# Moving some residual and branch additions of the merge and output-projection groups from VectorE onto accumulating DMAs, with the follow-on work rescheduled

A Trainium2 kernel in Tile, reviewed for correctness before it was run.

## The reference

~~~python
import jax, jax.numpy as jnp
from jax import lax
import numpy as np
D_MODEL = 1024
BATCH = 1
SEQ = 1024
DEPTH = 1
CHUNK = 64
RET_HEADS = 4
RET_QK_DIM = 256
RET_V_DIM = 256
RET_QK = RET_HEADS * RET_QK_DIM
RET_V = RET_HEADS * RET_V_DIM
POOL_WINDOWS = (2, 4, 8, 16)
POOL_GROUPS = 4
POOL_GROUP_DIM = 256
POOL_WIDTH = POOL_GROUPS * POOL_GROUP_DIM
N_BRANCH = 2
IN_WIDTH = 2 * RET_QK + 2 * RET_V + POOL_WIDTH + N_BRANCH * D_MODEL
D_FF = 2816
ROPE_BASE = 10000.0
NORM_EPS = 1e-6
FFN_RES_WEIGHT = 0.5
kernel_name = "hybrid_retention_pool_macaron"
def rmsnorm(x, g):
    xf = x.astype(jnp.float32)
    y = xf * lax.rsqrt(jnp.mean(xf * xf, axis=-1, keepdims=True) + NORM_EPS)
    return (y * g.astype(jnp.float32)).astype(x.dtype)
def swiglu_ffn(x, w_in, w_out):
    gate, up = jnp.split(x @ w_in, 2, axis=-1)
    return (jax.nn.silu(gate) * up) @ w_out
def rotary(x):
    s, d = x.shape[1], x.shape[-1]
    half = d // 2
    inv_freq = ROPE_BASE ** (-jnp.arange(half, dtype=jnp.float32) / half)
    ang = jnp.arange(s, dtype=jnp.float32)[:, None] * inv_freq[None, :]
    cos = jnp.cos(ang)[None, :, None, :].astype(x.dtype)
    sin = jnp.sin(ang)[None, :, None, :].astype(x.dtype)
    x1, x2 = x[..., :half], x[..., half:]
    return jnp.concatenate([x1 * cos - x2 * sin, x1 * sin + x2 * cos], axis=-1)
def retention(q, k, v):
    b, s, h, dk = q.shape
    dv = v.shape[-1]
    nc = s // CHUNK
    log_gamma = jnp.log(1.0 - 2.0 ** (-5.0 - jnp.arange(h, dtype=jnp.float32)))
    idx = jnp.arange(CHUNK, dtype=jnp.float32)
    inner_decay = jnp.exp(log_gamma[:, None, None] * jnp.abs(idx[:, None] - idx[None, :]))
    q_decay = jnp.exp(log_gamma[None, :] * (idx[:, None] + 1.0))
    k_decay = jnp.exp(log_gamma[None, :] * (CHUNK - 1.0 - idx[:, None]))
    chunk_decay = jnp.exp(log_gamma * CHUNK)
    qc = q.reshape(b, nc, CHUNK, h, dk)
    kc = k.reshape(b, nc, CHUNK, h, dk)
    vc = v.reshape(b, nc, CHUNK, h, dv)
    scores = jnp.einsum("bnchd,bnshd->bnhcs", qc, kc) * inner_decay[None, None]
    inner = jnp.einsum("bnhcs,bnshe->bnche", scores, vc)
    def step(state, inp):
        q_i, k_i, v_i = inp
        cross = jnp.einsum("bchd,bhde->bche", q_i * q_decay[None, :, :, None], state)
        new_state = state * chunk_decay[None, :, None, None] + jnp.einsum(
            "bchd,bche->bhde", k_i * k_decay[None, :, :, None], v_i)
        return new_state, cross
    state0 = jnp.zeros((b, h, dk, dv), jnp.float32)
    xs = (qc.transpose(1, 0, 2, 3, 4), kc.transpose(1, 0, 2, 3, 4), vc.transpose(1, 0, 2, 3, 4))
    _, cross = lax.scan(step, state0, xs)
    out = inner + cross.transpose(1, 0, 2, 3, 4)
    return out.reshape(b, s, h, dv)
def multiscale_pool(p, w_group, scale):
    b, s, _ = p.shape
    pf = p.astype(jnp.float32).reshape(b, s, POOL_GROUPS, POOL_GROUP_DIM)
    cs = jnp.concatenate([jnp.zeros((b, 1, POOL_GROUPS, POOL_GROUP_DIM), jnp.float32),
                          jnp.cumsum(pf, axis=1)], axis=1)
    t = jnp.arange(s, dtype=jnp.float32)
    outs = []
    for g, w in enumerate(POOL_WINDOWS):
        cs_g = cs[:, :, g]
        shifted = jnp.pad(cs_g[:, : s + 1 - w], ((0, 0), (w - 1, 0), (0, 0)))
        count = jnp.minimum(t + 1.0, float(w))[None, :, None]
        outs.append((cs_g[:, 1:] - shifted) / count - pf[:, :, g])
    pooled = jnp.stack(outs, axis=2)
    mixed = jnp.einsum("bsgc,gcd->bsgd", pooled, w_group.astype(jnp.float32))
    return (mixed.reshape(b, s, POOL_WIDTH) * scale.astype(jnp.float32)).astype(p.dtype)
def setup_inputs(seed: int = 0) -> dict:
    key = jax.random.key(seed)
    ks = jax.random.split(key, 20)
    f32 = jnp.float32
    def nrm(k, shape, fan_in):
        return jax.random.normal(k, shape, f32) * (fan_in ** -0.5)
    def gain(k, shape):
        return 1.0 + 0.02 * jax.random.normal(k, shape, f32)
    return {
        "x": jax.random.normal(ks[0], (BATCH, SEQ, D_MODEL), f32),
        "norm_ffn1": gain(ks[1], (DEPTH, D_MODEL)),
        "ffn1_w_in": nrm(ks[2], (DEPTH, D_MODEL, 2 * D_FF), D_MODEL),
        "ffn1_w_out": nrm(ks[3], (DEPTH, D_FF, D_MODEL), D_FF),
        "norm_mix": gain(ks[4], (DEPTH, D_MODEL)),
        "w_in": nrm(ks[5], (DEPTH, D_MODEL, IN_WIDTH), D_MODEL),
        "gate_bias": 0.02 * jax.random.normal(ks[6], (DEPTH, N_BRANCH, D_MODEL), f32),
        "pool_w": nrm(ks[7], (DEPTH, POOL_GROUPS, POOL_GROUP_DIM, POOL_GROUP_DIM), POOL_GROUP_DIM),
        "pool_scale": gain(ks[8], (DEPTH, POOL_WIDTH)),
        "w_ret_up": nrm(ks[9], (DEPTH, RET_V, D_MODEL), RET_V),
        "w_pool_up": nrm(ks[10], (DEPTH, POOL_WIDTH, D_MODEL), POOL_WIDTH),
        "w_out": nrm(ks[11], (DEPTH, D_MODEL, D_MODEL), D_MODEL),
        "norm_ffn2": gain(ks[12], (DEPTH, D_MODEL)),
        "ffn2_w_in": nrm(ks[13], (DEPTH, D_MODEL, 2 * D_FF), D_MODEL),
        "ffn2_w_out": nrm(ks[14], (DEPTH, D_FF, D_MODEL), D_FF),
        "norm_final": gain(ks[15], (D_MODEL,)),
    }
def reference(x, norm_ffn1, ffn1_w_in, ffn1_w_out, norm_mix, w_in, gate_bias, pool_w,
              pool_scale, w_ret_up, w_pool_up, w_out, norm_ffn2, ffn2_w_in, ffn2_w_out,
              norm_final):
    b, s, _ = x.shape
    split_points = [RET_QK, 2 * RET_QK, 2 * RET_QK + RET_V, 2 * RET_QK + 2 * RET_V,
                    2 * RET_QK + 2 * RET_V + POOL_WIDTH]
    h = x
    for l in range(DEPTH):
        h = h + FFN_RES_WEIGHT * swiglu_ffn(rmsnorm(h, norm_ffn1[l]), ffn1_w_in[l], ffn1_w_out[l])
        u = rmsnorm(h, norm_mix[l])
        proj = u @ w_in[l]
        q, k, v, g_ret, p, gates = jnp.split(proj, split_points, axis=-1)
        q = rotary(q.reshape(b, s, RET_HEADS, RET_QK_DIM))
        k = rotary(k.reshape(b, s, RET_HEADS, RET_QK_DIM)) * (RET_QK_DIM ** -0.5)
        v = v.reshape(b, s, RET_HEADS, RET_V_DIM)
        ret = retention(q.astype(jnp.float32), k.astype(jnp.float32), v.astype(jnp.float32))
        ret = ret * lax.rsqrt(jnp.mean(ret * ret, axis=-1, keepdims=True) + NORM_EPS)
        ret = ret.reshape(b, s, RET_V).astype(proj.dtype) * jax.nn.silu(g_ret)
        pool_out = multiscale_pool(p, pool_w[l], pool_scale[l])
        gate = jax.nn.sigmoid(gates.reshape(b, s, N_BRANCH, D_MODEL) + gate_bias[l])
        merged = gate[:, :, 0] * (ret @ w_ret_up[l]) + gate[:, :, 1] * (pool_out @ w_pool_up[l])
        h = h + merged @ w_out[l]
        h = h + FFN_RES_WEIGHT * swiglu_ffn(rmsnorm(h, norm_ffn2[l]), ffn2_w_in[l], ffn2_w_out[l])
    return rmsnorm(h, norm_final)
_drawn_inputs = setup_inputs
def setup_inputs(seed=0):
    import zlib
    import numpy as np
    out = dict(_drawn_inputs(seed))
    spreads = {}
    factors = {'norm_ffn1': 5.562,
     'norm_mix': 3.919,
     'gate_bias': 8.0,
     'pool_scale': 20.9,
     'norm_ffn2': 21.38,
     'norm_final': 8.187}
    for name, (base, spread) in spreads.items():
        noise = np.random.default_rng([zlib.crc32(name.encode()), seed]).standard_normal(out[name].shape)
        drawn = base * np.exp(spread * noise) if base else spread * noise
        out[name] = __import__('jax').numpy.asarray(drawn.astype(out[name].dtype))
    for name, factor in factors.items():
        out[name] = (out[name] * factor).astype(out[name].dtype)
    return out
~~~

## The kernel before

This version passed the check below.

Parts that the change does not touch are left out, as marked.

~~~python
from collections import deque
from contextlib import ExitStack, contextmanager
from itertools import chain
import numpy as np
import concourse.bass as bass
from concourse import mybir
from concourse._compat import with_exitstack
F32 = mybir.dt.float32
F32R = mybir.dt.float32r
BF16 = mybir.dt.bfloat16
AF = mybir.ActivationFunctionType
ALU = mybir.AluOpType
ADD, SUB, MUL = ALU.add, ALU.subtract, ALU.mult
P = 128
S = 1024
D = 1024
KT = D // P
H = S // 2
DFF = 2816
FT = DFF // P
FH = FT // 2
NH = 4
HD = 256
CHUNK = 64
EPS = 1e-6
V_FFN1, V_MIX, V_FFN2, V_FINAL, V_SCALE, V_B0, V_B1, V_ONE = (i * KT for i in range(8))
NV = 8 * KT
C_ID, C_ONE, C_CNT, C_KDEC, C_EPS = 0, P, 2 * P, 2 * P + 64, 2 * P + 72
NC = 2 * P + 80
SPAN = 2 * P
LOG_DECAY = np.log(1.0 - 2.0 ** (-5.0 - np.arange(NH, dtype=np.float64)))
N_PS, N_SUM, N_IDLE = 6, 2, 6
LINE, APART = 64, 22
N_MV, N_T4, N_RAW, N_WT, N_TL, N_C2 = 28, 9, 4, 5, 4, 8
LOOK = 4
BY_OPERAND = (0, 4, 1, 3, 2, 6, 5)
class Flow:
    def __init__(self):
        self.back, self.rate = deque(), 2
    def run(self, steps):
        ahead = deque()
        for step in chain(steps, [None] * LOOK):
            if step is not None:
                step[0]()
            ahead.append(step)
            if len(ahead) > LOOK:
                done = ahead.popleft()
                if done is not None:
                    done[1]()
                    self.some(self.rate)
    def some(self, n):
        while n and self.back:
            self.back.popleft()()
            n -= 1
    def until(self, ready):
        while not ready():
            self.back.popleft()()
    def add(self, *work):
        self.back.extend(work)
@with_exitstack
def block_kernel(ctx: ExitStack, tc, x, x_tok, x_two, vecs, f1_in, f1_out, w_in, w_v, pool_w, w_ret, w_pool, w_o,
                 f2_in, f2_out, f2_far, g_row, rope, decay, consts, out, out_tok):
    nc = tc.nc
    mm = nc.tensor.matmul
    tt = nc.vector.tensor_tensor
    stt = nc.vector.scalar_tensor_tensor
    act = nc.scalar.activation
    copy = nc.scalar.copy
    soon = tc.high_priority
    flow = Flow()
    cp = ctx.enter_context(tc.tile_pool(name="cp", bufs=1))
    sb = ctx.enter_context(tc.tile_pool(name="sb", bufs=1))
    ps = ctx.enter_context(tc.tile_pool(name="ps", bufs=N_PS, space=bass.MemoryType.PSUM))
    dr = ctx.enter_context(tc.tile_pool(name="dr", bufs=1, space=bass.MemoryType.DRAM))
    def mv(name):
        return sb.tile([P, 2, H], F32R, tag="mv", bufs=N_MV, name=name)
    def wt(name, at=0):
        w = sb.tile([P, S + LINE], F32R, tag="wt", bufs=N_WT, name=name)
        return w[:, at : at + S].rearrange("p (z i c) -> p z i c", z=2, i=4)
    def wide(name):
        return sb.tile([P, S], F32, tag="mv", bufs=N_MV, name=name)
    def raw(name):
        return sb.tile([P, S], F32, tag="raw", bufs=N_RAW, name=name)
    def tl(name):
        return sb.tile([P, S], F32, tag="tl", bufs=N_TL, name=name)
    def t4(name):
        return sb.tile([P, S], F32, tag="t4", bufs=N_T4, name=name)
    def c2(name):
        return sb.tile([P, H], F32, tag="c2", bufs=N_C2, name=name)
    def bank(name):
        return ps.tile([P, H], F32, tag="ps", name=name)
    def sum_bank(name):
        return ps.tile([P, H], F32, tag="sum", bufs=N_SUM, name=name)
    def load(dst, src):
        nc.sync.dma_start(dst, src)
    def eights(name):
        return sb.tile([P, 32], F32, tag="ss", bufs=2, name=name)[:, :8]
    def spill(name, n, width=S):
        return [dr.tile([P, width], F32, tag=f"{name}{i}", name=f"{name}{i}") for i in range(n)]
    def half(t, j):
        return t[:, j * H : (j + 1) * H]
    LO, HI = slice(0, HD), slice(HD, H)
    def half_of(t, j):
        return t[:, (LO, HI)[j]]
    def flat(w, j, n=4):
        return w[:, j, :n].rearrange("p a b -> p (a b)")
    def split(hi, lo, src):
        copy(hi, src)
        tt(lo, src, hi.bitcast(F32), SUB)
    def split_scaled(hi, lo, src, by):
        act(hi, src, AF.Copy, scale=by)
        stt(lo, src, by, hi.bitcast(F32), MUL, SUB)
    def operand(src, name):
        m = mv(name)
        split(m[:, 0], m[:, 1], src)
        return m
    def weights(src, name, at=0):
        w = wt(name, at)
        n = src.shape[-1] // P
        split(flat(w, 0, n), flat(w, 1, n), src)
        return w
    def mm3(dst, w, m, start, stop):
        mm(dst, w[0], m[0], start=start, stop=False, skip_group_check=True)
        mm(dst, w[0], m[1], start=False, stop=False, skip_group_check=True)
        mm(dst, w[1], m[0], start=False, stop=stop, skip_group_check=True)
    def parts(m, at=slice(None)):
        return m[:, 0, at], m[:, 1, at]
    def in_turns(x):
        return x.rearrange("p (o b a) -> p o a b", b=2, a=4)
    def in_row(x):
        return x.rearrange("p (o a b) -> p o a b", b=2, a=4)
    def back(x):
        return x.rearrange("p (o a b) -> p o b a", b=2, a=4)
    def in_lines(x):
        return x.rearrange("p (o b a) -> p o b a", b=2, a=4)
    def moving(m, at=slice(None)):
        return [in_turns(x) for x in parts(m, at)]
    vec = cp.tile([P, NV], F32, name="vec")
    neg = cp.tile([P, NV], F32, name="neg")
    cst = cp.tile([P, NC], F32, name="cst")
    load(vec, vecs)
    warm = cp.tile([P, 1], F32, name="warm")
# ... lines 143 to 145 left out
    cp.tile([P, 8], F32, name="line")
    zero = sb.tile([P, 2 * H], BF16, tag="c2", bufs=N_C2, name="zero")[:, :H]
# ... lines 148 to 153 left out
    ones_r = cp.tile([P, P], F32R, name="ones_r")
    def inverse_root(sums, n, name, eps=None):
        m = sums.shape[-1]
        def st(k):
            return sb.tile([P, 8], F32, tag="st", bufs=10, name=f"{name}{k}")[:, :m]
        v, r0, r1, t = st("v"), st("r0"), st("r1"), st("t")
        for z, e in enumerate(eps or (EPS,)):
            at = slice(z * m // len(eps), (z + 1) * m // len(eps)) if eps else slice(0, m)
            nc.vector.tensor_scalar(v[:, at], sums[:, at], 1.0 / n, e, MUL, ADD)
        act(r0, v, AF.Sqrt)
# ... lines 164 to 166 left out
        r = sb.tile([P, 8], F32, tag="rt", bufs=3, name=f"{name}r")[:, :m]
# ... lines 168 to 175 left out
    def spread(r, name, diagonals=None):
        n = r.shape[-1]
        b = bank(f"{name}b")[:, : n * P]
        r2 = sb.tile([P, 2, 8], F32R, tag="r2", bufs=1, name=f"{name}r2")
        split(r2[:, 0, :n], r2[:, 1, :n], r)
        if diagonals:
            wide_dg = sb.tile([P, S], F32R, tag=diagonals[0], bufs=diagonals[1], name=f"{name}dg")
        for z in range(2):
            if diagonals:
                dg = half(wide_dg, z)[:, : n * P]
            else:
                dg = sb.tile([P, H], F32R, tag="c2", bufs=N_C2, name=f"{name}dg{z}")[:, : n * P]
# ... lines 188 to 195 left out
    class Norm:
# ... lines 197 to 203 left out
        def square(self, mt, tokens, src):
            if self.ssq is None:
                self.ssq = t4(f"{self.name}ssq")
            dst = self.ssq[:, tokens]
# ... lines 208 to 214 left out
    class Next(Norm):
        turns = True
        def __init__(self, name, gain, keep=None):
# ... lines 218 to 220 left out
            self.t3s = set()
        def quarter(self, mt, tokens, tile):
            src = tile[:, tokens]
            self.tiles[mt, tokens.start // H] = src
            if self.keep is not None:
                load(self.keep[mt][:, tokens], src)
            self.square(mt, tokens, src)
        def put(self, n, i, src, by=None):
            m = mv(f"{self.name}{n}{i}")
            self.M[n, i] = m
            if by is None:
                split(m[:, 0], m[:, 1], src)
            else:
                split_scaled(m[:, 0], m[:, 1], src, by)
        def g(self, mt, v=None):
            if self.gain is None:
                return None
            v = vec if v is None else v
            return v[:, self.gain + mt : self.gain + mt + 1]
        def r11(self, i):
# ... lines 241 to 243 left out
        def r22(self, i):
            if self.gain is None:
                return
            R22 = self.tiles[i + 4, 1]
            act(R22, R22, AF.Copy, scale=self.g(i + 4))
        def less(self, dst, a, b, i):
            if self.gain is None:
                tt(dst, a, b, SUB)
            else:
# ... lines 253 to 276 left out
        def t4_(self, i):
            R21, T2 = self.tiles[i + 4, 0], self.tiles[i, 0]
            if self.gain is None:
                tt(R21, R21, T2, SUB)
            else:
                stt(R21, R21, self.g(i + 4), T2, MUL, SUB)
            self.put("T4", i, R21)
        def blocks(self, R, tags, over=False):
# ... lines 285 to 291 left out
            def difference(n, z):
# ... lines 293 to 298 left out
                else:
                    tag, bufs = left[n]
                    if (R, n) not in self.made:
                        self.made[R, n] = sb.tile([P, 2, H], F32R, tag=tag, bufs=bufs, name=f"{self.name}{R}{n}")
                    m, at = self.made[R, n], (LO, HI)[z]
                self.Y[R, n, z] = moving(m, at)
                split(m[:, 0, at], m[:, 1, at], to)
                if z and n == "y4":
                    self.ready.add(R)
            work = []
            for z in range(2):
                work.append(lambda z=z: (sums(z), difference("y1", z)))
                work.append(lambda z=z: difference("y3", z))
                work.append(lambda z=z: (difference("y2", z), difference("y4", z)))
            return work
        def block(self, R, n, z):
# ... lines 315 to 322 left out
        def stats(self, sums=None, between=(), diagonals=None):
            def roots():
                t = sums if sums is not None else token_sums(self.ssq, range(8), self.name)
                self.r_tok = inverse_root(t, D, self.name)
            def row(q):
                if not q:
                    self.row = t4(f"{self.name}rb")
                to, b = half(self.row, q), spread(self.r_tok[:, 4 * q : 4 * q + 4], f"{self.name}{q}", diagonals)
                if sums is not None:
                    to, b = in_row(to), in_turns(b)
                copy(to, b)
                if q:
                    self.rb = self.row
# ... lines 336 to 340 left out
        def rms(self):
            flow.until(lambda: self.rb is not None)
            return self.rb
    class Group(list):
        pass
    def strassen(nx, wa, wb, name, evac, end, begin=None, shared=(), dest=None):
# ... lines 347 to 355 left out
        def prep_w(n):
            def go():
                if n == "L11":
                    blocks()
                elif n in ("S2", "S3") and "S1" not in t:
                    combine("S1", "L21", "L22", ADD)
                if n == "S2":
                    combine("S2", "S1", "L11", SUB)
                elif n == "S3":
                    t["S3"] = t["L21"]
                    tt(t["S3"], t["L11"], t["L21"], SUB)
                if n == "S4" or 3 in shared and n == "S1":
                    t["S4"] = t["S2"]
                    tt(t["S4"], t["L12"], t["S2"], SUB)
                t["w", n] = weights(t[n], f"{name}w{n}")
            return go
        def prod(dst, w, m, start, stop):
            for i in range(4):
                mm3(t[dst], parts(t["w", w], i), moving(nx.operand(m, i)), start and i == 0, stop and i == 3)
        def u(n):
            t[n] = c2(f"{name}{n}")
            return t[n]
        def b1():
# ... lines 379 to 383 left out
            with soon():
                copy(t["b"], t["a"])
        def b6():
            prod("b", "S2", "T2", False, False)
            with soon():
                copy(u("v"), t["b"])
        def fourth():
            if "b5" in t and "p7" in t:
                with soon():
                    evac((1, 1), t["b"], t["p7"])
# ... lines 394 to 397 left out
        def b7():
            t["e"] = bank(f"{name}e")
            prod("e", "S3", "T3", True, False)
            with soon():
                copy(u("p7"), t["e"])
            fourth()
        def b2():
# ... lines 405 to 415 left out
        def last(f):
            def go():
                f()
                t["ends"] = t.get("ends", 0) + 1
                if t["ends"] == 2:
                    end()
# ... lines 422 to 427 left out
    def common(nx, A, B, n):
        src, to, which, R = ("L12", "a", (0, 0), "R21") if n == 2 else ("S4", "b", (0, 1), "R22")
        w, t, a, b = {}, {}, A.t, B.t
        def prep1():
# ... lines 432 to 443 left out
        def prod(dst, k, at, m, start=False):
            for z in range(2):
                mm3(dst, parts(w[k], at + z), nx.block(R, m, z), start and z == 0, z == 1)
        def one():
            x, y = (bank(f"{A.name}{k}{n}") for k in "xy")
            t["x"], t["A"], t["B"] = x, A.dest(which), B.dest(which)
            prod(x[:, LO], "x", 0, (0, 0), True)
            with soon():
                copy(t["A"][:, LO], x[:, LO])
            prod(y[:, HI], "s12", 0, "y1", True)
            with soon():
                copy(t["B"][:, HI], y[:, HI])
            prod(a[to][:, LO], "x", 2, (1, 0))
        def two():
# ... lines 458 to 463 left out
        def three():
# ... lines 465 to 467 left out
            with soon():
                copy(t["B"][:, LO], x[:, LO])
                tt(t["B"][:, HI], x[:, LO], t["B"][:, HI], ADD)
                B.finish[n]()
# ... lines 472 to 474 left out
    BY_SUM = (0, 3, 1, 4, 2, 6, 5)
    def pairs(nx, groups, last):
        groups = list(groups)
        for n in range(0, len(groups), 2):
            A, B = (g((3,)) for g in groups[n : n + 2])
# ... lines 480 to 483 left out
            yield B[6]
    def then(step, work):
        def body():
            step[1]()
            flow.add(*work)
        return step[0], body
    def pairs_of_both(nx, groups, first, some, ahead):
        groups = list(groups)
        A, B = (g(()) for g in groups[:2])
        steps = [g[m] for m in first for g in (A, B)]
        n = 2
        if len(groups) % 2:
            C = groups[n](())
# ... lines 497 to 501 left out
        for k, n in enumerate(range(n, len(groups), 2)):
            A, B = (g((2, 3) if k >= some else (3,)) for g in groups[n : n + 2])
# ... lines 504 to 521 left out
    def two_by_two(groups, order, between=None):
        groups = list(groups)
        for z in range(0, len(groups), 2):
            pair = [g() for g in groups[z : z + 2]]
            for n in order:
                a, b = (steps[n] for steps in pair)
                yield a
                def both(b=b, z=z, n=n):
# ... lines 530 to 558 left out
    def ffn_in(nx, w, ops, name, ahead, start=None):
        R, T, B, T4 = ops
        hid = {}
        def group(g):
            gate_up = {}
            def dest(which):
                tile, j = which
                if tile not in gate_up:
                    gate_up[tile] = (tl if start and g == 0 else t4)(f"{name}{'gu'[tile]}{g}")
                return half(gate_up[tile], j)
            later = []
            def evac(which, in0, in1):
                tile, j = which
                dst, rms = dest(which), nx.rb
# ... lines 573 to 621 left out
    def plain_group(nx, blocks, name, evac, end):
        t, w = {}, {}
        def step(o, i, j):
            def prep():
                if j == 0:
# ... lines 627 to 640 left out
    def ffn_out(nx, ops, ready, w, res, name, sink, end, fetched, last=None, beyond=None):
# ... lines 642 to 653 left out
        TOP, LOW = range(4), range(4, 8)
# ... lines 655 to 722 left out
        def step(n, f, k, where, start, after):
            o = {}
            def prep():
                L, X = f(k)
# ... lines 727 to 739 left out
            return prep, body
        def quarter(mt, j):
            return half(acc[mt], j)
        def onto(mt, j, where, i):
            with soon():
                tt(quarter(mt, j), bk[where, i], p1s[i], ADD)
# ... lines 746 to 811 left out
        L, X = {}, {}
# ... lines 813 to 899 left out
    def project(kind, n):
# ... lines 901 to 903 left out
        scaled = kind in "gpt"
        def dest(which):
            tile, j = which
            if tile not in pair:
                pair[tile] = t4(f"{name}{'AB'[tile]}")
            return half(pair[tile], j)
        def evac(which, in0, in1):
            j, dst = which[1], dest(which)
            if in1 is not None:
# ... lines 913 to 943 left out
        def swish(i):
            act(pair[i], pair[i], AF.Silu)
            load(gs[2 * n + i], pair[i])
            if i:
                stored.add(name)
        def gate(i):
            mt = 2 * n + i
            for j in range(2):
                z = c2(f"{name}z{i}{j}")
                act(in_row(z), in_turns(half(pair[i], j)), AF.Sigmoid, bias=vec[:, V_B0 + mt : V_B0 + mt + 1])
                load(half(gates[mt], j), z)
            if i:
                stored.add(name)
        def window(i):
            win = 2 << n
            t = {}
            def double(step):
                s = t.get("s", pair[i])
                o = t["s"] = t4(f"{name}s{i}_{step}")
                tt(o[:, step:], s[:, step:], s[:, : S - step], ADD)
                copy(o[:, :step], s[:, :step])
            def mean():
                z, s = pair[i], t["s"]
                edge = sb.tile([P, 16], F32, tag="edge", bufs=2, name=f"{name}e{i}")
                tt(edge, s[:, :16], cst[:, C_CNT + 16 * n : C_CNT + 16 * n + 16], MUL)
                tt(edge, edge, z[:, :16], SUB)
                stt(s, s, 1.0 / win, z, MUL, SUB)
                copy(s[:, :16], edge)
                load(pooled[2 * n + i], s)
                if i:
# ... lines 974 to 985 left out
    def values():
# ... lines 987 to 1011 left out
        bk = {}
        def step(L, R, k, where, start, after):
            w = []
            def prep():
                t = weights(block(L, k), f"v{L}w{k}")
                w.extend(in_turns(flat(t, z)) for z in range(2))
            def body():
                if start and k == 0:
                    for i in range(4):
                        bk[where, i] = (sum_bank if where == "b" and i < N_SUM else bank)(f"v{L}{i}")
                m = nx.operand(R, k)
                for i in range(4):
                    mm3(bk[where, i], parts(m, slice(i * P, (i + 1) * P)), w, start and k == 0, k == 3)
                    if k == 3:
                        with soon():
# ... lines 1027 to 1039 left out
        def result(o, j, other=None):
            def after(i, b):
                c = c2(f"vc{o}{j}{i}")
                if other is None:
                    copy(c, b)
                else:
                    tt(c, b, other(i), ADD)
# ... lines 1047 to 1050 left out
        def after1(i, b):
            p1s[i] = c2(f"vp1{i}")
            copy(p1s[i], b)
        def after6(i, b):
            copy(keep("h", i), b)
        def after5(i, b):
            copy(keep("f", i), b)
        def product(L, R, where, start, f):
            return [step(L, R, k, where, start, f) for k in range(4)]
        yield from product("L11", "R11", "a", True, after1)
        for k, p in enumerate(zip(product("S2", "T2", "a", False, after6), product("S1", "T1", "b", True, after5))):
# ... lines 1062 to 1070 left out
    turned = [(kind, n) for n in range(3) for kind in "qk"]
    heavy = [o for pair in zip(turned, [("p", n) for n in (1, 3, 2, 0)]) for o in pair] + turned[4:]
    order = [*(o for pair in zip(heavy, light) for o in pair), ("q", 3), ("k", 3), *light[len(heavy) :]]
    def projections():
        yield from values()
# ... lines 1076 to 1079 left out
    M = {}
# ... lines 1081 to 1088 left out
    def pool(n):
        Mg, w = {}, []
        def prep():
# ... lines 1092 to 1095 left out
            if n % 2 == 0:
                r = blocks["pw"] = raw(f"pw{n}")
                for j in range(2):
                    load(half(r, j), pool_w[n + j])
            w.append(weights(half(blocks["pw"], n % 2), f"pw{n}"))
        def body():
            for i in range(2):
# ... lines 1103 to 1108 left out
                for j in range(2):
                    m = mv(f"po{mt}{j}")
                    with soon():
                        split_scaled(m[:, 0], m[:, 1], dst[j], vec[:, V_SCALE + mt : V_SCALE + mt + 1])
                    M[mt].append(m)
        return prep, body
    def pool_up():
        gate, stores = {}, {}
        for mt in range(KT):
            def begin(mt=mt):
                await_stored(f"t{(KT + mt) // 2}")
                if mt < KT - 1:
                    r = raw(f"pg{mt}")
                    load(r, gates[KT + mt])
                    gate[mt] = [half(r, j) for j in range(2)]
                    stores[mt] = [(pm[mt], r)]
                    return
                gate[mt] = [c2(f"pg{mt}{j}") for j in range(2)]
                for j, g in enumerate(gate[mt]):
                    load(g, half(gates[KT + mt], j))
                stores[mt] = [(half(pm[mt], j), g) for j, g in enumerate(gate[mt])]
            def evac(dst, mt=mt):
                for j, g in enumerate(gate.pop(mt)):
                    tt(g, dst[j], g, MUL)
                for to, at in stores.pop(mt):
                    load(to, at)
            yield from plain(M.get, KT, w_pool[mt], f"pu{mt}", evac, begin,
                             (sum_bank, sum_bank if mt < 4 else bank))
    def fillers():
# ... lines 1138 to 1146 left out
    def operand_row(name):
        return sb.tile([P, S], F32R, tag="mv", bufs=N_MV, name=name)
    def by_token(get, scale, name, n=2):
        slots = []
        at = pieces(operand_row, 4 * n, name)
        for jj in range(n):
            b = bank(f"{name}b{jj}")
            for z in range(2):
                for i in range(2):
                    j = 2 * jj + z
                    nc.tensor.transpose(b[:, z * HD + i * P : z * HD + (i + 1) * P], get(i)[:, j * P : (j + 1) * P],
                                        ident)
            for z in range(2):
                sl = slice(z * HD, (z + 1) * HD)
                hi, lo = at[4 * jj + 2 * z : 4 * jj + 2 * z + 2]
                with soon():
                    split_scaled(hi, lo, b[:, sl], scale(2 * jj + z))
                slots.append((hi, lo))
        return slots
    def col(t, n):
        return t[:, n : n + 1]
    class Unit:
        def __init__(self, h, nh):
            self.h, self.nh, self.name, self.mid = h, nh, f"{h}{nh}", None
        def loads(self):
            await_stored(f"q{self.h}", f"k{self.h}", f"v{self.name}")
            at = slice(self.nh * H, (self.nh + 1) * H)
            self.src = {}
            def tile(name):
                return wide(name) if self is units[0] else tl(name)
            r = self.src["v"] = tile(f"v{self.name}")
            rows = vs[self.h // 2 * 2 + self.nh][:, self.h % 2 * S : (self.h % 2 + 1) * S]
# ... lines 1179 to 1185 left out
            if self.nh == 0:
                self.dec = sb.tile([P, H], F32, tag="dec", bufs=1, name=f"dec{self.h}")
# ... lines 1188 to 1190 left out
        def turn(self):
# ... lines 1192 to 1194 left out
            for n in "qk":
                A, B = (half(self.src[n], z) for z in range(2))
# ... lines 1197 to 1205 left out
        def values(self):
            self.V = [operand(half(self.src["v"], n), f"v{self.name}{n}") for n in range(2)]
            if self.nh == 0:
                self.by = sb.tile([P, 32], F32, tag="by", bufs=2, name=f"by{self.h}")
# ... lines 1210 to 1220 left out
        def scores(self):
            self.sm = []
            row = [sb.tile([P, S], F32R, tag="t4", bufs=N_T4, name=f"sm{self.name}{z}") for z in range(2)]
            for j in range(2):
                wid = SPAN - j * P
                b = bank(f"s{self.name}{j}")
                for s in range(2):
                    at, to = s * SPAN + j * P, b[:, s * SPAN : (s + 1) * SPAN]
                    for i in range(2):
                        w, m = parts(self.K[i], slice(at, at + P)), self.Q[i][:, :, at : at + wid]
                        first, final = s == 0 and i == 0, i == 1
                        if j == 0:
                            mm3(to, w, (m[:, 0], m[:, 1]), first, final)
# ... lines 1234 to 1239 left out
                with soon():
                    src = b
                    if j:
                        both, src = b.rearrange("p (s z c) -> p s z c", s=2, z=2), c
                        sums = c[:, :n].rearrange("p (s c) -> p s c", s=2)
                        copy(sums, both[:, :, 1])
                        tt(sums, both[:, :, 0], sums, ADD)
                    for s in range(2):
                        at = slice(s * wid, (s + 1) * wid)
                        stt(c[:, at], src[:, at], self.row(8, 2 * s + j), self.dec[:, :wid], MUL, MUL)
                    split(m[0], m[1], c[:, :n])
                self.sm.append(m)
        def cell(self, b, t):
            return b[:, (t % 2) * HD : (t % 2 + 1) * HD]
        def v(self, j):
            o = (j % 2) * HD
            return parts(self.V[j // 2], slice(o, o + HD))
        def into(self, s):
            first = s not in self.ob
# ... lines 1259 to 1261 left out
        def inner(self, s):
            b, first = self.into(s)
            for j, t in ((0, 0), (0, 1), (1, 1)):
                at = s * (SPAN - j * P) + (t - j) * P
                mm3(self.cell(b, t), [x[:, at : at + P] for x in self.sm[j]], self.v(2 * s + j), first and t == 0, j == t)
        def update(self, s):
            b = bank(f"st{self.name}{s}")
            for i in range(2):
                for j in range(2):
                    w = [x[:, i * P : (i + 1) * P] for x in self.kd[2 * s + j]]
                    mm3(b[:, i * HD : (i + 1) * HD], w, self.v(2 * s + j),
                        i == 0 and j == 0, j == 1)
            now = c2(f"sf{self.name}{s}")
            m = sb.tile([P, 2, H], F32R, tag="t4", bufs=N_T4, name=f"state{self.name}{s}")
            with soon():
                if self.nh == 0 and s == 0:
                    split(m[:, 0], m[:, 1], b)
                    copy(now, b)
                else:
                    stt(now, self.total, float(np.exp(SPAN * LOG_DECAY[self.h])), b, MUL, ADD)
# ... lines 1282 to 1284 left out
        def across(self, s, state):
            b, first = self.into(s)
            for t in range(2):
                at = s * SPAN + t * P
                for i in range(2):
                    mm3(self.cell(b, t), parts(self.Q[i], slice(at, at + P)),
                        parts(state, slice(i * HD, (i + 1) * HD)), first and i == 0 and t == 0, i == 1)
        def updates(self):
            self.mid = self.update(0)
            if self.nh == 0:
                self.state = self.update(1)
        def products(self):
            self.ob = {}
            if self.mid is None:
                self.updates()
            if self.nh == 1:
# ... lines 1301 to 1304 left out
        def outputs(self):
            o = self.O[self.nh] = t4(f"o{self.name}")
            tiles = [o[:, t * HD : (t + 1) * HD] for t in range(4)]
            for s in range(2):
                copy(half(o, s), self.ob[s])
            for t in range(4):
                junk = c2(f"junk{self.name}{t}")
# ... lines 1312 to 1345 left out
    def retention():
        filler = fillers()
        def fill(n=1):
            for _ in range(n):
                f = next(filler, None)
                if f is not None:
                    yield f
        yield units[0].operands, units[0].values
        for n, u in enumerate(units):
# ... lines 1355 to 1360 left out
                if u.nh == 1:
                    u.normalise()
                else:
                    after.follow(u)
            if n < 3:
                yield none, u.scores
                yield none, u.keys
            else:
                yield none, u.keys
                yield none, u.scores
                yield none, u.updates
            yield from fill()
            if after:
                yield after.loads, lambda after=after: (after.values(), after.turn())
            yield none, rest
            late = u.nh == 0 and n
            if n < 3 or late:
                yield from fill()
            if late:
                yield none, units[n - 1].finish
        yield none, lambda: take(range(6))
        yield from fill(2)
        yield none, units[-1].finish
        yield none, lambda: take((6, 7))
        yield from fill(2 * KT)
    mg = Next("mg", None)
    def after(nx):
        def t2(i):
            if i not in nx.t1s:
                nx.r22(i)
            nx.t2(i)
        return {0: nx.r11, 4: nx.r21, 1: t2, 3: nx.t3, 2: nx.t1, 6: nx.t4_, 5: nx.p22}
    def two_groups(z):
        at, gt = (2 * z, 2 * z + 1), {}
        def fetch(which):
            tile, j = which
            gt[which] = tl(f"rg{z}_{tile}{j}")
            for n, i in enumerate(at):
                load(half(gt[which], n), half(gates[i + 4 * tile], j))
        def group(n, i):
            pair = [None, None]
            name = f"ru{i}"
            def begin():
                for tile in range(2):
                    pair[tile] = t4(f"{name}{tile}")
                    load(pair[tile], pm[i + 4 * tile])
                if n == 0:
                    for which in ((0, 0), (1, 1), (1, 0)):
                        fetch(which)
            def evac(which, in0, in1):
                tile, j = which
                dst, h = half(pair[tile], j), c2(f"{name}h{tile}{j}")
                if in1 is not None:
                    tt(h, in0, in1, ADD)
                    in0 = h
                tt(h, in0, half(gt[which], n), MUL)
                tt(dst, dst, h, ADD)
                mg.tiles[i + 4 * tile, j] = dst
                if n == 1 and which == (0, 0):
                    fetch((0, 1))
            return lambda: strassen(up, w_ret[i], w_ret[i + 4], name, evac, none, begin)
        return [group(n, i) for n, i in enumerate(at)]
    def out_group(i):
        pair = [None, None]
        name = f"wo{i}"
        def begin():
            for z in range(2):
                pair[z] = t4(f"{name}{z}")
                load(pair[z], h1[i + 4 * z])
        def evac(which, in0, in1):
            tile, j = which
            dst = half(pair[tile], j)
            tt(dst, in0, dst, ADD)
            if in1 is not None:
                tt(dst, dst, in1, ADD)
            flow.add(lambda: ffn2.quarter(i + 4 * tile, slice(j * H, (j + 1) * H), pair[tile]))
        return lambda: strassen(mg, w_o[i], w_o[i + 4], name, evac, none, begin)
    def handed(nx, last):
        f = after(nx)
        def between(pair, n):
            if pair == 0:
                if n == BY_OPERAND[-1]:
                    flow.add(*(lambda m=m, i=i: m(i) for i in range(2) for m in (nx.r22, nx.sum1, nx.sum3)))
                return
            flow.add(*(lambda i=i: f[n](i) for i in range(2)))
            for m in {4: (0,), 6: (4,)}.get(n, ()):
                flow.add(*(lambda i=i: f[m](i) for i in range(2, 4)))
            if n == BY_OPERAND[-1]:
                rest = [lambda m=m, i=i: f[m](i) for m in (1, 3, 2, 6, 5) for i in range(2, 4)]
                last(rest)
        return between
    def merge():
        yield from two_by_two(two_groups(0) + two_groups(1), BY_OPERAND, handed(mg, lambda rest: flow.add(*rest)))
        yield from two_by_two((out_group(i) for i in range(4)), BY_OPERAND,
                              handed(ffn2, lambda rest: (flow.add(*rest[:4]), ffn2.stats(between=rest[4:]))))
    ffn2 = Next("n3", V_FFN2, h2)
    ops2 = spill("r2", FH), spill("t2", FH), spill("b2", FH), spill("m2", FH, H)
    class Last(Norm):
        tiles, rows, banks, sums = {}, {}, {}, {}
        def quarter(self, mt, tokens, tile):
            self.tiles[mt] = tile
            if tokens.start:
                self.square(mt, tokens, tile[:, tokens])
        def turn(self, tiles, n):
            b = bank(f"{self.name}t{n}")
            for i, t in enumerate(tiles):
                nc.tensor.transpose(b[:, i * P : (i + 1) * P], t[:, n * P : (n + 1) * P], ident)
            return b
        def turned(self, acc):
            def gains():
                self.row = wide(f"{self.name}row")
                load(self.row, g_row)
                act(self.row, self.row, AF.Copy, scale=-0.5)
                self.ssq_e = eights(f"{self.name}sse")
            def done(n):
                o = self.rows[n] = wide(f"{self.name}o{n}")
                b = self.turn([acc[mt] for mt in range(4)], n)
                act(half(o, 1), b, AF.Square, accum_out=self.ssq_e[:, n : n + 1])
                tt(half(o, 0), b, half(self.row, 0), MUL)
                v = self.sums[n] = sb.tile([P, 8], F32, tag="st", bufs=10, name=f"{self.name}e{n}")[:, :1]
                nc.vector.tensor_scalar(v, self.ssq_e[:, n : n + 1], 1.0 / D, EPS, MUL, ADD)
            def rest(n):
                b = self.turn([acc[mt] for mt in range(4, 8)], n)
                if n < N_SUM:
                    self.banks[n] = sum_bank(f"{self.name}s{n}")
                    copy(self.banks[n], b)
                else:
                    copy(half(self.rows[n], 1), b)
            return gains, *(lambda f=f, n=n: f(n) for n in range(4) for f in (done, rest))
        def seed(self, n, b):
            self.banks[n] = b
            copy(b, half(self.rows[n], 1))
        def bank(self, n):
            flow.until(lambda: n in self.banks)
            return self.banks[n]
        def finish(self, n):
            o, b = self.rows[n], self.banks[n]
            def st(k):
                return sb.tile([P, 8], F32, tag="st", bufs=10, name=f"{self.name}{k}{n}")[:, :1]
# ... lines 1500 to 1511 left out
        def end(self, part):
            if part != 3:
                return
            tokens = slice(H, S)
            at = {}
            def stats():
# ... lines 1518 to 1525 left out
    def second():
        for n, step in enumerate(ffn_in(ffn2, f2_in, ops2, "c", lambda: fetch_rows(f2_out, "d"))):
            flow.rate = 1
            yield step
        flow.rate = 2
    flow.run(chain(ffn1(), projections(), retention(), merge(), second(),
                   ffn_out(ffn2, ops2, ops_done.setdefault("c", set()), f2_out, h2, "d", fin.quarter, fin.end, fetched, fin, f2_far)))
    flow.some(-1)
def tables():
# ... lines 1535 to 1594 left out
def kernel(**inputs):
# ... lines 1596 to 1600 left out
    args = [nc.dram_tensor(f"in_{n}", a.shape, F32, kind="ExternalInput").ap() for n, a in arrays.items()]
    args.append(nc.dram_tensor("out_0", (KT, P, S), F32, kind="ExternalOutput").ap())
    args.append(nc.dram_tensor("out_1", (4, P, D), F32, kind="ExternalOutput").ap())
# ... lines 1604 to 1611 left out
~~~

## The change

Evacuating a Strassen quadrant in `two_groups` and `out_group` used to add a prefetched DRAM operand (`pm` or `h1`) on VectorE. For selected diagonal quadrants the product is now written straight to the tile, and a GpSimd-queue DMA with `accum_op=ADD` adds the DRAM operand in place. The matching half is no longer preloaded. Follow-on work (`ffn2.quarter`, and `r11` for groups 2 and 3) is queued later, to give the DMA time to land.

~~~diff
--- before.py
+++ after.py
@@ -92,8 +92,10 @@
     def sum_bank(name):
         return ps.tile([P, H], F32, tag="sum", bufs=N_SUM, name=name)
     def load(dst, src):
         nc.sync.dma_start(dst, src)
+    def onto(dst, src):
+        nc.gpsimd.dma_start(dst, src, accum_op=ADD)
     def eights(name):
         return sb.tile([P, 32], F32, tag="ss", bufs=2, name=name)[:, :8]
     def spill(name, n, width=S):
         return [dr.tile([P, width], F32, tag=f"{name}{i}", name=f"{name}{i}") for i in range(n)]
@@ -1402,9 +1404,12 @@
             name = f"ru{i}"
             def begin():
                 for tile in range(2):
                     pair[tile] = t4(f"{name}{tile}")
-                    load(pair[tile], pm[i + 4 * tile])
+                    if z:
+                        load(half(pair[tile], 1 - tile), half(pm[i + 4 * tile], 1 - tile))
+                    else:
+                        load(pair[tile], pm[i + 4 * tile])
                 if n == 0:
                     for which in ((0, 0), (1, 1), (1, 0)):
                         fetch(which)
             def evac(which, in0, in1):
@@ -1412,39 +1417,59 @@
                 dst, h = half(pair[tile], j), c2(f"{name}h{tile}{j}")
                 if in1 is not None:
                     tt(h, in0, in1, ADD)
                     in0 = h
-                tt(h, in0, half(gt[which], n), MUL)
-                tt(dst, dst, h, ADD)
+                if z and tile == j:
+                    tt(dst, in0, half(gt[which], n), MUL)
+                    onto(dst, half(pm[i + 4 * tile], j))
+                else:
+                    tt(h, in0, half(gt[which], n), MUL)
+                    tt(dst, dst, h, ADD)
                 mg.tiles[i + 4 * tile, j] = dst
                 if n == 1 and which == (0, 0):
                     fetch((0, 1))
             return lambda: strassen(up, w_ret[i], w_ret[i + 4], name, evac, none, begin)
         return [group(n, i) for n, i in enumerate(at)]
+    waiting = []
     def out_group(i):
         pair = [None, None]
         name = f"wo{i}"
         def begin():
             for z in range(2):
                 pair[z] = t4(f"{name}{z}")
-                load(pair[z], h1[i + 4 * z])
+                if i > 1 or z == 0:
+                    load(half(pair[z], 1 - z), half(h1[i + 4 * z], 1 - z))
+                else:
+                    load(pair[z], h1[i + 4 * z])
         def evac(which, in0, in1):
             tile, j = which
             dst = half(pair[tile], j)
+            step = lambda: ffn2.quarter(i + 4 * tile, slice(j * H, (j + 1) * H), pair[tile])
+            if tile == j and (i > 1 or tile == 0):
+                if in1 is not None:
+                    tt(dst, in0, in1, ADD)
+                else:
+                    copy(dst, in0)
+                onto(dst, half(h1[i + 4 * tile], j))
+                waiting.append(step)
+                return
             tt(dst, in0, dst, ADD)
             if in1 is not None:
                 tt(dst, dst, in1, ADD)
-            flow.add(lambda: ffn2.quarter(i + 4 * tile, slice(j * H, (j + 1) * H), pair[tile]))
+            flow.add(step)
         return lambda: strassen(mg, w_o[i], w_o[i + 4], name, evac, none, begin)
     def handed(nx, last):
         f = after(nx)
         def between(pair, n):
+            if n in (3, 5):
+                flow.add(*waiting)
+                waiting.clear()
             if pair == 0:
                 if n == BY_OPERAND[-1]:
                     flow.add(*(lambda m=m, i=i: m(i) for i in range(2) for m in (nx.r22, nx.sum1, nx.sum3)))
                 return
             flow.add(*(lambda i=i: f[n](i) for i in range(2)))
-            for m in {4: (0,), 6: (4,)}.get(n, ()):
+            for m in {3: (0,), 6: (4,)}.get(n, ()):
                 flow.add(*(lambda i=i: f[m](i) for i in range(2, 4)))
             if n == BY_OPERAND[-1]:
                 rest = [lambda m=m, i=i: f[m](i) for m in (1, 3, 2, 6, 5) for i in range(2, 4)]
                 last(rest)
~~~

## The check

The check is the build for the chip, then a run in the instruction-level simulator with its race detector on. The run must end, and the outputs must be finite and agree with the reference within bounds. The ways it can end:

A. it passes
B. a data race: two accesses to the same memory (SBUF, PSUM or DRAM) that nothing orders, a PSUM bank conflict among them
C. a semaphore race: a wait that different increments can meet, or an increment or clear that is not ordered with a wait and can change what the wait sees
D. deadlock or hang: instructions wait on each other for ever, whether the build finds the cycle, the simulator stops, or the run times out
E. NaN or inf turns up in an output or on the way
F. wrong values: finite, but they differ from the reference by more than the check allows
G. a read of memory that was never written or still holds another tile's data, or an access out of bounds
H. the build refuses the kernel: no space, an operand or instruction that the hardware rules do not allow, or a check of the builder such as low-precision accumulation
I. the chip stops the program with an error

## The review, before the run

**Which half is loaded and which is accumulated.**
- In `two_groups` with `z` set, `begin` loads `half(pair[tile], 1 - tile)`. `evac` accumulates exactly when `tile == j`, so each half is either loaded or freshly written, never both.
- In `out_group`, `begin` uses `i > 1 or z == 0` and `evac` uses `tile == j and (i > 1 or tile == 0)`. These are the same predicate. For `i` of 0 or 1 and tile 1, the whole tile is loaded and both halves take the old path.
- No half is added twice, and none is read unwritten: `tt(dst, ...)` or `copy(dst, in0)` fills it before `onto`.

**Ordering of the accumulate.** The DMA reads and writes `dst` after a VectorE or ScalarE write of the same bytes. Even if it is tracked only as a write, that is a write-after-write that Tile orders by semaphore. The `pm` and `h1` spills are Tile DRAM tiles, so the DMA source is ordered behind the store. Later readers (`r11`, `square`, the `keep` store) wait for the DMA. No other accumulate touches those bytes.

**DMA rules.** The Trainium skill's DMA page allows accumulation only from the GpSimd queue. `onto` uses that queue, both sides are F32, and there is no cast. A row is 512 elements.

**`waiting` and the queue, in the order 0, 4, 1, 3, 2, 6, 5.**
- The operand map in `after` suggests quadrant (0,0) completes at step 4, (1,1) at step 2, (1,0) at 6 and (0,1) at 5.
- First output pair: the (0,0) quarters for groups 0 and 1 wait from step 4 and are flushed at 3. `r11(0)` and `r11(1)` are queued only at step 0 of the next pair.
- Second pair: the (0,0) quarters are flushed at 3. That flush precedes `t3(0..1)` and the moved `r11(2..3)` in the same `between` call.
- The (1,1) quarters wait from 2 and are flushed at 5, ahead of `p22(0..1)`, the `rest` list (whose `t2` calls `r22`) and `stats`. All sixteen quarters therefore precede the token sums.
- During the `mg` pass `waiting` is empty, and nothing is left over at the end.
- `flow.until` cannot empty the deque early. Operands for the next product list are needed only by bodies that follow the last `between`.

**Slots.**
- `t4`: the first write of each pair tile is still the load in `begin`, so the order is unchanged. Four output groups of two tiles plus `ssq` make 9, equal to `N_T4`. The `ssq` write moves to about body 8; group 2's `begin` comes at body 15, so their order holds.
- `mv`: after steps 0, 4, 1, 3 of the last pair the old operands release 4, 8, 12, 16 slots. The new ones need 2, 4, 6, 10, which is less pressure than before.
- Two quarters now sit ahead of `p22(0)` in the queue when `ffn_in` starts. `p22` needs only an `mv` slot and its own tile, so no cycle forms with a waiting `t4`.
- `c2`: `h` is created but never written for (0,0) with `z` set. The existing `line` tile is also never written, and it built.

**Names and operands.** The `onto` inside `ffn_out` is local and does not capture the new one. Each VectorE instruction has at most one PSUM input. `copy(dst, in0)` is a plain ScalarE PSUM read.

**Numerics.** The additions stay F32 and only their order changes. The order of squares into `ssq` also shifts. The first `ssq` write for the second token half already came from row tile 4, so that code cannot rely on row tile 0 being first.

**Least trusted place: SBUF room for GpSimd descriptors.**
- The tags `mv`, `wt`, `raw`, `tl`, `t4` and `c2` alone sum to 28·4096 + 5·4352 + (4 + 4 + 9)·4096 + 8·2048 = 222,464 bytes, or 217.25 KiB, before the smaller tags and constants.
- The skill's SBUF page gives about 208 KiB usable after the 16 KiB descriptor scratch. The passing version must therefore have shrunk that scratch, in lines not shown.
- `load` uses only the sync queue. If the scratch is zero, the new GpSimd DMAs could be refused at build.
- Each transfer is small, so a small ring would do. The choice of quadrants also looks tuned against working builds.

Chances: A 70%, B 3%, C 1%, D 6%, E 1%, F 5%, G 3%, H 10%, I 1%.

Forecast: A.

## The result

The version passed the check. It also gave the right result on a Trainium2 chip.

## Why

The version built, ran clean under the simulator with its race detector, and matched the reference there and on a chip. No run with a part left out is shown, so each "slip" below is reasoned from the code and was not run.

**Half loaded against half accumulated.** In `two_groups` with `z` set, `begin` loads only half `1 - tile`, and `evac` takes the new path exactly for `z and tile == j`. In `out_group` the load condition `i > 1 or z == 0` and the evacuation condition `tile == j and (i > 1 or tile == 0)` select the same tiles. Every accumulated half is first filled by `tt` or `copy`, and every other half still has its load. Had the two conditions differed, one of two things would have followed: without `i > 1` in `evac` only, the old `tt(dst, in0, dst, ADD)` would have read a half that was never loaded; without it in `begin` only, the new path would have overwritten a half loaded for nothing.

**Order around the accumulate.** `onto(dst, ...)` follows the engine write of the same `dst`. It precedes `square`, the `keep` store and the operand builders, all of which name the same bytes. Tile derives the waits from those accesses, and no hand-written semaphore is involved. The Trainium skill's page "DMA: Bandwidth & Descriptors" warns that a write landing between an accumulate's read and its write is lost, so these waits matter. The race detector raised nothing. The same page allows accumulation only from GpSimd, which `nc.gpsimd.dma_start(dst, src, accum_op=ADD)` obeys.

**The delayed quarters.** The `waiting` list holds six steps over the output pass: (0,0) for four groups and (1,1) for groups 2 and 3. `Next.quarter` is what sets `self.tiles[mt, ...]`, and the deque runs first in, first out.
- In the second pair, (0,0) ends at step 4 and is flushed at 3. The change from `{4: (0,), 6: (4,)}` to `{3: (0,), 6: (4,)}` puts `r11` for groups 2 and 3 behind that flush, within the same call.
- With the old key, those `r11` steps would have stood in the deque ahead of the quarters that enter their tiles. If `r11` looks its tile up as `r22` does, the Python build would have stopped on a missing key.
- The (1,1) quarters are flushed at 5. That is before the `rest` list, whose `t2` calls `r22`, and before `stats`. A flush at 3 alone would have left them out.
- `flow.add(*waiting)` stands at the top of `between`, before the other additions. At the bottom it would have failed as the old key would.

**Late binding.** `step` is a lambda that runs much later. It captures `tile`, `j`, `i` and `pair`, which belong to one call of `evac` or `out_group`, so each stored step keeps its own values. Lambdas made in one loop that captured its variables without defaults would have run the last quarter several times.

**Slots.** Each pair tile still gets its first write from a load in `begin`, so the order of first writes for the groups' own tiles is kept. Four groups with two tiles each, plus `ssq`, make 9, which equals `N_T4`. The later `r11` steps ask for `mv` slots later than before, not earlier.

**SBUF room.** The tags `mv`, `wt`, `raw`, `tl`, `t4` and `c2` alone take 217.25 KiB of 224 KiB, so a full 16 KiB descriptor scratch cannot fit beside them. The build accepted ten accumulating DMAs of 256 KiB each all the same.

**Not settled.** The evidence does not show how much scratch was set aside or whether the simulator models the descriptor rings. The exact steps at which the quadrants end are inferred from `after` and the visible bodies, because parts of `strassen` are left out. Whether the change saves time is not shown.

## On a chip

A simulator pass alone leaves open whether accumulating DMAs see settled bytes under real timing. Here a Trainium2 run also gave the right result, which closes this point for that run, though not for every possible timing.

## The review in hindsight

The forecast was right. The deciding step was the trace of `waiting`: "the (0,0) quarters are flushed at 3. That flush precedes `t3(0..1)` and the moved `r11(2..3)` in the same `between` call." It linked the changed key in `handed` to the delayed quarters, which is where the change was easiest to get wrong. The check that "These are the same predicate" closed the risk of an unwritten or doubly added half.

The place called least trusted, descriptor room for GpSimd, did not fail. The 217.25 KiB arithmetic was sound. The setting that would have decided it was not in the visible code, so 10% for H was a reasonable reserve.

The slot argument was partly inference: "After steps 0, 4, 1, 3 of the last pair the old operands release 4, 8, 12, 16 slots" relies on parts of `strassen` that are left out.

## What to carry to other kernels

When an addition moves from an engine to an accumulating DMA, compare the condition that skips the preload with the condition that takes the new path, for every tile and half. When work is delayed to give the DMA time, trace every consumer through the queue and confirm that the delayed step is flushed ahead of it, including in the last trip. Check that the DMA is issued from GpSimd, that every earlier access to the same bytes has finished before it is issued, and that every later one waits for its completion.
